# A change to a kernel

A Trainium2 kernel in raw Bass. Each change is traced through the code before it is run; then its result is given, and at the end why.

## The inputs

From the reference program:

~~~python
D_MODEL = 1024
BATCH = 1
SEQ = 256
DEPTH = 2
DEC_BATCH = 1
DEC_SEQ = 256
PAST_LEN = 128
HA = 8
D_NOPE = 64
D_ROPE = 32
D_V = 64
D_CQ = 384
D_C = 256
ROPE_BASE = 10000.0
QB = 128
MLA_SCALE = (D_NOPE + D_ROPE) ** -0.5
HB = 8
KVB = 2
GQ = HB // KVB
HD = 64
WINDOW = 128
WB = 128
WIN_SCALE = HD ** -0.5
NUM_BUCKETS = 32
MAX_DIST = 128
N_GROUPS = 4
EPG = 8
N_EXPERTS = N_GROUPS * EPG
TOP_K = 2
D_EXPERT = 256
MOE_BLK = 256
SPLITS = [D_CQ, D_CQ + D_C, D_CQ + D_C + D_ROPE,
          D_CQ + D_C + D_ROPE + HB * HD,
          D_CQ + D_C + D_ROPE + HB * HD + KVB * HD,
          D_CQ + D_C + D_ROPE + HB * HD + 2 * KVB * HD,
          D_CQ + D_C + D_ROPE + HB * HD + 2 * KVB * HD + D_MODEL]
N_IN = SPLITS[-1] + D_MODEL
EPS = 1e-6
NEG = -1e30
kernel_name = 'hybrid_mla_wingqa_hiermoe_encoder'
_drawn_inputs = setup_inputs
def setup_inputs(seed: int = 0) -> dict:
    key = jax.random.key(seed)
    ks = jax.random.split(key, 24)
    L, D, F, E = DEPTH, D_MODEL, D_EXPERT, N_EXPERTS
    def nrm(k, shape, scale):
        return jax.random.normal(k, shape, jnp.float32) * scale
    return {
        'x_prompt': nrm(ks[0], (BATCH, SEQ, D), 1.0),
        'x_sample': nrm(ks[1], (DEC_BATCH, DEC_SEQ, D), 1.0),
        'rel_bias': nrm(ks[2], (NUM_BUCKETS, HB), 0.5),
        'ln_mix': 1.0 + nrm(ks[3], (L, D), 0.02),
        'w_in': nrm(ks[4], (L, D, N_IN), D ** -0.5),
        'ln_cq': 1.0 + nrm(ks[5], (L, D_CQ), 0.02),
        'ln_ckv': 1.0 + nrm(ks[6], (L, D_C), 0.02),
        'w_uq': nrm(ks[7], (L, D_CQ, HA * (D_NOPE + D_ROPE)), D_CQ ** -0.5),
        'w_ukv': nrm(ks[8], (L, D_C, HA * (D_NOPE + D_V)), D_C ** -0.5),
        'w_oa': nrm(ks[9], (L, HA * D_V, D), (HA * D_V) ** -0.5),
        'sink': nrm(ks[10], (L, HB), 0.5),
        'w_ob': nrm(ks[11], (L, HB * HD, D), (HB * HD) ** -0.5),
        'w_out': nrm(ks[12], (L, D, D), D ** -0.5),
        'ln_ffn': 1.0 + nrm(ks[13], (L, D), 0.02),
        'w_gr': nrm(ks[14], (L, D, N_GROUPS), D ** -0.5),
        'b_gr': nrm(ks[15], (L, N_GROUPS), 0.01),
        'w_er': nrm(ks[16], (L, D, E), D ** -0.5),
        'b_er': nrm(ks[17], (L, E), 0.01),
        'w_gate': nrm(ks[18], (L, E, D, F), D ** -0.5),
        'w_up': nrm(ks[19], (L, E, D, F), D ** -0.5),
        'w_down': nrm(ks[20], (L, E, F, D), F ** -0.5),
        'ln_final': 1.0 + nrm(ks[21], (D,), 0.02),
    }
def setup_inputs(seed=0):
    import zlib
    import numpy as np
    out = dict(_drawn_inputs(seed))
    spreads = {}
    factors = {'ln_mix': 3.139,
     'ln_cq': 4.628,
     'sink': 41.064,
     'b_gr': 11.657,
     'ln_final': 20.648,
     'b_er': 3.184}
    for name, (base, spread) in spreads.items():
        noise = np.random.default_rng([zlib.crc32(name.encode()), seed]).standard_normal(out[name].shape)
        drawn = base * np.exp(spread * noise) if base else spread * noise
        out[name] = __import__('jax').numpy.asarray(drawn.astype(out[name].dtype))
    for name, factor in factors.items():
        out[name] = (out[name] * factor).astype(out[name].dtype)
    return out
~~~

## The kernel

This version passes the check below. Parts that the changes do not touch are left out, as marked.

~~~python
from contextlib import ExitStack
import numpy as np
import concourse.bass as bass
from concourse import mybir
F32 = mybir.dt.float32
F32R = mybir.dt.float32r
I32 = mybir.dt.int32
ALU = mybir.AluOpType
ACT = mybir.ActivationFunctionType
AX = mybir.AxisListType
P = 128
D = 1024
L = 2
S = 256
T = 2 * S
C = T // P
KD = D // P
H = 8
NOPE, ROPE, DV = 64, 32, 64
D_CQ, D_C = 384, 256
KVB, HD = 2, 64
N_IN = 3488
N_TOK = D_CQ + D_C + ROPE
COL_QB = N_TOK
COL_KB = COL_QB + H * HD
COL_VB = COL_KB + KVB * HD
COL_GA = COL_VB + KVB * HD
COL_GB = COL_GA + D
MLA_SCALE = (NOPE + ROPE) ** -0.5
WIN_SCALE = HD ** -0.5
WINDOW = 128
BUCKETS, MAX_DIST = 32, 128
NG, EPG = 4, 8
NE = NG * EPG
F = 256
FC = F // P
EPS = 1e-6
NEG = -1e30
BLK = 64
MAX_PASS = T // BLK
PAIRS = NE // 2
GROUPS = NE // 4
SLOT = 6144
TW = 3 * P
RING = 2 * SLOT
USED = 15
SPLITS = 5 + KD + 4
PARTS = ((D_CQ, N_TOK - D_CQ, 0), (0, D_CQ, 2304), (COL_QB, 256, 5376), (COL_QB + 256, 256, 7424), (COL_KB, 256, 9472))
# ... lines 49 to 57 left out
    half = BUCKETS // 2
# ... lines 59 to 78 left out
def encoder_kernel(nc, x_prompt, x_sample, rel_bias, w_in, ln_cq, ln_ckv, w_uq, w_ukv, w_oa,
# ... lines 80 to 82 left out
    with ctx:
        def sb(name, shape, dt=F32):
            return ctx.enter_context(nc.sbuf_tensor(name, shape, dt))
        def sem(name):
            return ctx.enter_context(nc.semaphore(name))
        bias_by_rel = nc.dram_tensor("bias_by_rel", [H, 4 * P], F32, kind="Internal").ap()
        bias_rows = nc.dram_tensor("bias_rows", [H, P, 4 * P], F32, kind="Internal").ap()
        expert_rows = nc.dram_tensor("expert_rows", [NE * BLK, D], F32, kind="Internal").ap()
        ARENA = 33800
        ring = sb("ring", [P, RING])
        ring_address = nc.sbuf_base - 4 * RING
        arena = sb("arena", [P, ARENA])
        arena_address = nc.sbuf_base - 4 * ARENA
        def place(at, n):
            return ring[:, at:at + n] if at < RING else arena[:, at - RING:at - RING + n]
        def split_place(name, at, n):
            address = ring_address + 4 * at if at < RING else arena_address + 4 * (at - RING)
            return nc.alloc_sbuf_tensor_at(name, [P, n], F32R, offset=address)[:, :]
# ... lines 101 to 117 left out
        def take(n, at=None):
            if at is None:
                at = Place.at
                Place.at += n
            return arena[:, at:at + n], at
        soft, soft_at = take(2 * 4 * 257)
        probT, _ = take(2 * 4 * P * 2)
        hT_, hT_at = take(KD * T)
        bias_, _ = take(H * TW)
        ffn_at = Place.at
        qBT_, qBT_at = take(4 * T)
        kz_, _ = take(4 * T)
        vB_, _ = take(C * P)
        cT_, cT_at = take(5 * T)
        vA_, _ = take(C * H * DV)
        qk_, qk_at = take(8 * T)
        oT_, oT_at = take(2 * 4 * T)
        wq_, wq_at = take(3 * H * P)
        wk_, _ = take(2 * H * NOPE)
        kr4_, _ = take(C * P)
        rope_rows, _ = take(T)
        end_mix = Place.at
        htok_, _ = take(C * D, at=soft_at)
        ctok_, _ = take(C * N_TOK, at=oT_at)
        gates_, _ = take(4 * T, at=soft_at)
        makings, _ = take(4 * T, at=wq_at)
        Place.at = ffn_at
        slots23, slots23_at = take(2 * SLOT)
        xsT_, _ = take(2 * KD * P)
        sel_, _ = take(2 * C * P)
        seltmp_, _ = take(C * P)
        silu_, _ = take(2 * F)
        hid_, _ = take(2 * F)
        hidT_, _ = take(2 * FC * P)
        ysb_, _ = take(2 * D, at=hT_at)
        yg_, _ = take(2 * C * D, at=slots23_at)
        route_, _ = take(1600)
        logitsT, _ = take(T)
        end_ffn = Place.at
        assert max(end_ffn, end_mix) <= ARENA, (end_ffn, end_mix)
        def split_rows(name, at):
            return split_place(name, RING + at, 8 * T).rearrange("p (k t) -> p k t", k=KD)
        hT_in = split_rows("hT_in_high", qk_at), split_rows("hT_in_low", cT_at)
        hT_gate = split_rows("hT_gate_high", qBT_at), split_rows("hT_gate_low", wq_at)
        merged = split_rows("merged_high", cT_at), split_rows("merged_low", qk_at)
        class Weights:
            def __init__(self, name, at, high_at, n, k):
                self.flat = place(at, n)
                self.raw = self.flat.rearrange("p (k n) -> p k n", k=k)
                self.flat_high = split_place(name + "_high", high_at, n)
                self.flat_low = split_place(name + "_low", at, n)
                self.high = self.flat_high.rearrange("p (k n) -> p k n", k=k)
                self.low = self.flat_low.rearrange("p (k n) -> p k n", k=k)
        in_parts = [Weights(f"w_in{i}", PARTS[i][2], RING + high, PARTS[i][1] * KD, KD)
                    for i, high in enumerate((end_ffn, soft_at, wq_at, wq_at + 2048))]
        k_part = Weights("w_k", PARTS[4][2], RING + soft_at + 3 * T * 2, KD * P, KD)
        v_raw = ring[:, PARTS[4][2] + KD * P:PARTS[4][2] + 2 * KD * P].rearrange("p (k n) -> p k n", k=KD)
        CHUNK = 2 * 4 * P + 2 * KD * P
        gate_parts = [Weights(f"w_gates{b}", CHUNK * b + 1024, 2 * CHUNK + 2048 * b, 2048, 2 * KD) for b in range(2)]
        out_parts = [Weights(f"w_out{i}", at, high, 2048, 4) for i, (at, high) in
                     enumerate(((10240, RING + hT_at), (RING + soft_at + 2048, RING + hT_at + 2048), (0, 6144), (3072, 8192)))]
        uq_raw = ring[:, 0:3 * H * 96].rearrange("p (k n) -> p k n", k=3)
        ukv_raw = ring[:, 2304:2304 + 2 * H * P].rearrange("p (k n) -> p k n", k=2)
        soft = soft.rearrange("p (n c k) -> p n c k", n=2, c=4)
        probT = probT.rearrange("p (n b k i q) -> p n b k i q", n=2, b=2, k=2, i=2)
        hT = hT_.rearrange("p (k t) -> p k t", k=KD)
        win_bias = bias_.rearrange("p (h j) -> p h j", h=H)
# ... lines 185 to 191 left out
        oT = oT_.rearrange("p (m k t) -> p m k t", m=2, k=4)
# ... lines 193 to 208 left out
        def route(at, n, w):
            v = route_[:, at:at + C * n]
            return v.rearrange("p (c n) -> p c n", c=C) if w else v
        def stat(at, n):
            return small[:, at:at + n]
# ... lines 214 to 224 left out
        valid, where, srel, wpass, low = (stat(140 + 8 * i, 8).rearrange("p (k c) -> p k c", k=2) for i in range(5))
        most, npf = stat(180, 1), stat(181, 1)
        overs = stat(184, 8)
        bank = [ctx.enter_context(nc.psum_tensor(f"bank{i}", [P, 512], F32)) for i in range(8)]
# ... lines 229 to 231 left out
        bias_ps, bias_sb, bias_out, bias_rows_out, bias_in = (
            sem("bias_ps"), sem("bias_sb"), sem("bias_out"), sem("bias_rows_out"), sem("bias_in"))
        params_in = sem("params_in")
        in_in = [sem(f"in_in{i}") for i in range(5)]
        uq_in, ukv_in = sem("uq_in"), sem("ukv_in")
        chunk_in = [sem("chunk_in0"), sem("chunk_in1")]
        out_in = [sem(f"out_in{i}") for i in range(4)]
        w_high, w_low = sem("w_high"), sem("w_low")
        hT_low_ready, hT_gate_high, hT_gate_low = sem("hT_low_ready"), sem("hT_gate_high"), sem("hT_gate_low")
        dense_used = sem("dense_used")
        wq_built, wk_built = sem("wq_built"), sem("wk_built")
        sumsq_done, root_done = sem("sumsq_done"), sem("root_done")
        h_ready, hT_ps, hT_act, hT_dve = sem("h_ready"), sem("hT_ps"), sem("hT_act"), sem("hT_dve")
# ... lines 245 to 251 left out
        o_ps, oT_done = sem("o_ps"), sem("oT_done")
# ... lines 253 to 273 left out
        HEADS = 2 * H
        NZ, NZ_OUT = 17, 9
        NZ_K = 12
        PROJ_BEFORE = {13: 10}
        PROJ_AFTER = {1: 0, 2: 1, 3: 2, 4: 3, 5: 4, 6: 5, 9: 6, 10: 7, 11: 8, 12: 9, 13: 11}
        N_PARAM = 7
        IN_ORDER = {0: 0, 1: 1, 2: 2, 4: 3, 3: 4}
        def chunk_split(j):
            return 5 + j + (j >= 4) + (j >= 5)
        def out_split(i):
            return (9, 11, 15, 16)[i]
        def z_tile(t):
            if t < 4:
                return ctok[:, t, D_CQ:N_TOK], N_TOK - D_CQ
            if t < 8:
                return ctok[:, t - 4, 0:D_CQ], D_CQ
            if t < NZ_K:
                return qBT[:, t - 8, :], T
            return vB[:, t - NZ_K - 1, :], P
        def cT_bank(t):
            return bank[t if t < 4 else t - 2]
        def z_bank(t):
            return bank[4 + t % 4]
        block = ctx.enter_context(nc.Block())
        @block.sync
        def _(sp):
# ... lines 300 to 309 left out
            with sp.Fori(0, L) as l:
                def rows(w):
                    return w[bass.ds(l, 1)].rearrange("a r n -> (a r) n")
# ... lines 313 to 315 left out
                for i, (col, n, at) in enumerate(PARTS[0:4]):
                    sp.dma_start(in_parts[i].raw, w_in_l[:, :, col:col + n]).then_inc(in_in[i], 16)
                sp.dma_start(k_part.raw, w_in_l[:, :, COL_KB:COL_VB]).then_inc(in_in[4], 16)
                sp.dma_start(v_raw, w_in_l[:, :, COL_VB:COL_GA]).then_inc(in_in[4], 16)
                for dst, src in ((ln_cq_b, ln_cq), (ln_ckv_b, ln_ckv),
                                 (b_router[:, 0:NG], b_gr), (b_router[:, NG:], b_er), (sink_b[:, :], sink)):
                    sp.dma_start(dst, src[bass.ds(l, 1)].broadcast_to([P, src.shape[1]])).then_inc(params_in, 16)
                sp.dma_start(w_router[:, :, 0:NG], rows(w_gr).rearrange("(p k) n -> p k n", k=KD)).then_inc(params_in, 16)
                sp.dma_start(w_router[:, :, NG:], rows(w_er).rearrange("(p k) n -> p k n", k=KD)).then_inc(params_in, 16)
                sp.wait_ge(dense_used, l * USED + 1)
                sp.nop(nofuse=True)
                sp.dma_start(uq_raw, rows(w_uq).rearrange("(k p) n -> p k n", p=P)).then_inc(uq_in, 16)
                sp.dma_start(gain, gains[bass.ds(l * 2 + 1, 1)].broadcast_to([P, D])).then_inc(gain_in, 16)
                sp.wait_ge(dense_used, l * USED + 2)
                sp.nop(nofuse=True)
                sp.dma_start(ukv_raw, rows(w_ukv).rearrange("(k p) n -> p k n", p=P)).then_inc(ukv_in, 16)
                def load_out(i):
                    n, k = i // 2, i % 2
                    sp.dma_start(out_parts[i].raw, rows(w_out).rearrange("(k p) n -> p k n", p=P)[:, 4 * k:4 * k + 4, n * 512:(n + 1) * 512]).then_inc(out_in[i], 16)
                sp.wait_ge(dense_used, l * USED + 5)
                sp.nop(nofuse=True)
                load_out(0)
                for j in range(KD):
                    if j == 0:
                        sp.wait_ge(dense_used, l * USED + 6)
                        sp.nop(nofuse=True)
                        sp.wait_ge(wq_built, l + 1)
# ... lines 343 to 345 left out
                    if j == 2:
                        sp.wait_ge(o_ps, l * H + H)
                        sp.nop(nofuse=True)
                        load_out(1)
                    if j >= 2:
                        sp.wait_ge(dense_used, l * USED + 5 + j)
                        sp.nop(nofuse=True)
                    cols, at = j * P, CHUNK * (j % 2)
                    for i, w in enumerate((w_oa, w_ob)):
                        sp.dma_start(ring[:, at + i * 512:at + (i + 1) * 512].rearrange("p (k n) -> p k n", k=4),
                                     rows(w).rearrange("(k p) n -> p k n", p=P)[:, :, cols:cols + P]).then_inc(chunk_in[j % 2], 16)
                    for i, c0 in enumerate((COL_GA, COL_GB)):
                        sp.dma_start(gate_parts[j % 2].raw[:, i * KD:(i + 1) * KD, :], w_in_l[:, :, c0 + cols:c0 + cols + P]).then_inc(chunk_in[j % 2], 16)
                for i in (2, 3):
                    sp.wait_ge(dense_used, l * USED + 11 + i)
                    sp.nop(nofuse=True)
                    load_out(i)
                def load_pair(e, s, used):
                    if used is not None:
                        sp.wait_ge(gate_up_used, used)
                        sp.nop(nofuse=True)
                    for i in range(2):
                        for m, w in enumerate((w_gate, w_up)):
                            src = w[bass.ds(l, 1), bass.ds(e + i, 1)].rearrange("a b (p k) f -> (a b p) (k f)", k=KD)
                            sp.dma_start(slot[s + i][:, 2048 * m:2048 * (m + 1)], src).then_inc(gate_up_in[s + i], 16)
                    if used is not None:
                        sp.wait_ge(pair_used, used + 1)
                        sp.nop(nofuse=True)
                    for i in range(2):
                        src = w_down[bass.ds(l, 1), bass.ds(e + i, 1)].rearrange("a b (k p) d -> p (a b k) d", p=P)
                        sp.dma_start(slot[s + i][:, 4096:6144].rearrange("p (k d) -> p k d", k=FC), src).then_inc(down_in[s + i], 16)
# ... lines 377 to 406 left out
        def _(pool):
# ... lines 408 to 416 left out
            with pool.Fori(0, L) as l:
# ... lines 418 to 422 left out
                for c in range(C):
                    tok = slice(c * P, (c + 1) * P)
                    pool.wait_ge(hT_act, l * 8 + c + 1)
                    pool.wait_ge(hT_dve, l * 8 + c + 1)
                    pool.tensor_tensor(hT_in[1][:, :, tok], hT[:, :, tok], hT_in[0][:, :, tok], ALU.subtract).then_inc(hT_low_ready, 1)
                with pool.If(l < 1):
                    pool.wait_ge(bias_out, 16)
                    for h in range(H):
                        pool.dma_start(bias_rows[h], bias_by_rel[h:h + 1, :].broadcast_to([P, 4 * P])).then_inc(bias_rows_out, 16)
                    pool.wait_ge(bias_rows_out, 16 * H)
                    for h in range(H):
                        band = bass.AP(bias_rows.tensor, h * P * 4 * P + P - 1, [[4 * P - 1, P], [1, TW]])
                        pool.dma_start(win_bias[:, h, :], band).then_inc(bias_in, 16)
                raw = uq_raw.rearrange("p k (h n) -> p k h n", h=H)
                pool.wait_ge(dense_used, l * USED + 4)
                pool.wait_ge(uq_in, l * 16 + 16)
                pool.nop(nofuse=True)
# ... lines 440 to 480 left out
        def _(act):
# ... lines 482 to 487 left out
            def high_part(part, loaded, count):
                act.wait_ge(loaded, count)
                act.activation(part.flat_high, part.flat, ACT.Copy).then_inc(w_high, 1)
            def norm(ns, chunk_ready, transposed=True, split=False):
                for c in range(C + 1):
                    if c < C:
                        chunk_ready(c)
                        act.activation(htok_flat[:, c, :], x[:, c, :], ACT.Square, accum_out=sumsq[:, c:c + 1])
                        act.drain()
                        act.activation(root[:, c:c + 1], sumsq[:, c:c + 1], ACT.Sqrt, bias=eps, scale=1.0 / D).then_inc(root_done, 1)
                    if transposed and c >= 1:
                        i = 2 * (c - 1)
                        act.wait_ge(hT_ps, ns * 8 + i + 1)
                        copied = act.activation(hT[:, 0:4, (c - 1) * P:c * P],
                                                bank[i % 4][:, :].rearrange("p (k t) -> p k t", k=4), ACT.Copy)
                        if split:
                            copied = act.activation(hT_in[0][:, 0:4, (c - 1) * P:c * P],
                                                    bank[i % 4][:, :].rearrange("p (k t) -> p k t", k=4), ACT.Copy)
                        copied.then_inc(hT_act, 1)
# ... lines 507 to 509 left out
            with act.Fori(0, L) as l:
                def x_ready(c):
                    act.wait_ge(x_in[c], 16)
                    act.wait_ge(layer_done, l * C + c + 1)
# ... lines 514 to 543 left out
                for t in (0, 2, 4):
                    act.wait_ge(cT_ps, l * 6 + t + 1)
                    act.activation(cT[:, t, :], cT_bank(t)[:, :], ACT.Copy).then_inc(cT_act, 1)
                def value_copy(c):
                    act.wait_ge(v_ps, l * C + c + 1)
                    act.activation(vA[:, c, :], bank[4 + c % 3][:, :], ACT.Copy).then_inc(v_done, 1)
                def high_chunk(j):
                    if j >= 2:
                        act.wait_ge(dense_used, l * USED + 5 + j)
                    high_part(gate_parts[j % 2], chunk_in[j % 2], (l * 4 + j // 2 + 1) * 64)
                def proj_copy(t):
                    j, kind = t // 3, t % 3
                    act.wait_ge(proj_ps, l * 12 + t + 1)
                    if kind == 0:
                        act.activation(kh[0:64, j % 2, 0, :], bank[7][0:64, :], ACT.Copy).then_inc(proj_act, 1)
                    elif kind == 1:
                        act.activation(qh[0:64, j % 2, 0, :], bank[7][0:64, :], ACT.Copy).then_inc(proj_act, 1)
                    else:
                        act.activation(qh[64:128, j % 2, 1, :], bank[7][64:128, :], ACT.Copy).then_inc(proj_act, 1)
                for n in range(HEADS + 3):
                    if 2 <= n < HEADS + 2:
                        m = n - 2
                        act.wait_ge(probT_ps, l * HEADS + m + 1)
                        for b in range(2):
                            act.activation(probT[:, m % 2, b].rearrange("p k i q -> p (k i q)"), bank[4 + b][:, :], ACT.Copy)
                        act.drain().then_inc(probT_done, 1)
                    if n >= 4 and n % 2 == 0:
                        m = (n - 4) // 2
                        act.wait_ge(o_ps, l * H + m + 1)
                        act.activation(oT[:, 1 - m // 4, m % 4, :], bank[6][:, :], ACT.Copy).then_inc(oT_done, 1)
                    if n > HEADS:
                        high_chunk(n - HEADS - 1)
                    if n in PROJ_BEFORE:
                        proj_copy(PROJ_BEFORE[n])
                    if n < HEADS:
                        act.wait_ge(negmax_ready, l * HEADS + n + 1)
                        if n >= 2:
                            act.wait_ge(probT_ps, l * HEADS + n - 1)
                        if n >= 4:
                            act.wait_ge(rowinv_ready, l * HEADS + n - 3)
                        for c in range(C):
                            b, i = c // 2, c % 2
# ... lines 586 to 599 left out
                for j in range(KD):
                    if 1 <= j < KD - 1:
                        high_chunk(j + 1)
                    if j == KD - 1:
                        high_part(out_parts[2], out_in[2], l * 16 + 16)
                    act.wait_ge(merge_ps, l * KD + j + 1)
                    if j >= 2:
                        act.wait_ge(merge_done, l * KD + j - 1)
                    for m in range(2):
                        g = act.activation(gates[:, j % 2, m, :], bank[4 * (j % 2) + 2 + m][:, :], ACT.Sigmoid)
                    g.then_inc(gate_done, 1)
                    if j in (2, 3):
                        act.wait_ge(hT_gate_low, l + 1)
                        high_part(out_parts[j - 2], out_in[j - 2], l * 16 + 16)
                high_part(out_parts[3], out_in[3], l * 16 + 16)
                norm(l * 2 + 1, lambda c: act.wait_ge(x_mixed, l * 8 + 5 + c))
                act.wait_ge(logitsT_ps, l + 1)
                act.activation(logitsT[0:NG + NE, :], bank[4][0:NG + NE, :], ACT.Copy).then_inc(logitsT_done, 1)
                act.wait_ge(gshift_ready, l + 1)
                act.activation(route(160, NG, 1), route(144, NG, 1), ACT.Exp)
                act.activation(ratio, low[:, 0, :], ACT.Exp).then_inc(gexp_done, 1)
                act.wait_ge(passes_ready, l + 1)
                act.nop(nofuse=True)
                n_pass = act.value_load(passes[0:1, 0:1], min_val=1, max_val=MAX_PASS)
                def copy_xs(n, done, i):
                    act.wait_ge(xs_ps, done * 2 + i + 2)
                    act.activation(xsT[:, n, 4 * i:4 * i + 4, :], bank[i][:, :].rearrange("p (k s) -> p k s", k=4), ACT.Copy).then_inc(xs_done, 1)
                with act.Fori(0, n_pass):
                    seen = act.snap(passes_before)
# ... lines 629 to 650 left out
        def _(dve):
# ... lines 652 to 658 left out
            def norm_chunk(ns, c, perm=True):
                dve.wait_ge(root_done, ns * 4 + c + 1)
                dve.reciprocal(rstd[:, c:c + 1], root[:, c:c + 1])
                dve.drain()
                src, w, dst = x[:, c, :], gain, htok_flat[:, c, :]
                if perm:
                    src, w = (v.rearrange("p (n k) -> p k n", k=KD) for v in (src, w))
                    dst = htok[:, c]
                dve.scalar_tensor_tensor(out=dst, in0=src, scalar=rstd[:, c:c + 1], in1=w,
                                         op0=ALU.mult, op1=ALU.mult).then_inc(h_ready if perm else final_ready, 1)
            def norm_evac(ns, c, split=False):
                i = 2 * c + 1
                dve.wait_ge(hT_ps, ns * 8 + i + 1)
                copied = dve.tensor_copy(hT[:, 4:8, c * P:(c + 1) * P], bank[i % 4][:, :].rearrange("p (k t) -> p k t", k=4))
                if split:
                    copied = dve.tensor_copy(hT_in[0][:, 4:8, c * P:(c + 1) * P], bank[i % 4][:, :].rearrange("p (k t) -> p k t", k=4))
                copied.then_inc(hT_dve, 1)
            def low_part(l, order, part):
                dve.wait_ge(w_high, l * SPLITS + order + 1)
                dve.tensor_tensor(part.flat_low, part.flat, part.flat_high, ALU.subtract).then_inc(w_low, 1)
            def step(ins):
                dve.drain()
                return ins
# ... lines 682 to 685 left out
            with dve.Fori(0, L) as l:
# ... lines 687 to 741 left out
                def proj_copy(t):
                    j, kind = t // 3, t % 3
                    dve.wait_ge(proj_ps, l * 12 + t + 1)
                    if kind == 0:
                        dve.tensor_copy(kh[64:128, j % 2, 1, :], bank[7][64:128, :]).then_inc(proj_dve, 1)
                    elif kind == 1:
                        dve.tensor_tensor(qh[64:128, j % 2, 0, :], bank[7][64:128, :], rope_rows[64:128, :], ALU.mult).then_inc(proj_dve, 1)
                    else:
                        dve.tensor_tensor(qh[0:64, j % 2, 1, :], bank[7][0:64, :], rope_rows[0:64, :], ALU.mult).then_inc(proj_dve, 1)
                for n in range(HEADS + 1):
                    if n >= 1:
                        m = n - 1
                        dve.wait_ge(exp_done, l * HEADS + m + 1)
                        if m >= 2:
                            dve.wait_ge(prob_ready, l * HEADS + m - 1)
                        dve.reciprocal(rowinv[:, m % 2, :], rowsum[:, m % 4, :]).then_inc(rowinv_ready, 1)
                    if n in PROJ_BEFORE:
                        proj_copy(PROJ_BEFORE[n])
                    if n < HEADS:
                        dve.wait_ge(scores_ps, l * HEADS + n + 1)
                        if n >= 2:
                            dve.wait_ge(probT_ps, l * HEADS + n - 1)
                        mx = rowmax[:, n % 2, :]
                        if n < H:
# ... lines 766 to 778 left out
                            dve.tensor_scalar(negmax[:, n % 2, :], mx, -MLA_SCALE, None, ALU.mult).then_inc(negmax_ready, 1)
                    if n in PROJ_AFTER:
                        proj_copy(PROJ_AFTER[n])
                low_part(l, chunk_split(0), gate_parts[0])
                dve.wait_ge(hT_gate_high, l * 4 + 4)
                dve.wait_ge(proj_ps, l * 12 + 12)
                dve.tensor_tensor(hT_gate[1], hT, hT_gate[0], ALU.subtract).then_inc(hT_gate_low, 1)
                low_part(l, chunk_split(1), gate_parts[1])
                for j in range(KD):
                    if 1 <= j < KD - 1:
                        low_part(l, chunk_split(j + 1), gate_parts[(j + 1) % 2])
                    if j == KD - 1:
                        low_part(l, out_split(2), out_parts[2])
                    dve.wait_ge(gate_done, l * KD + j + 1)
                    for m in range(2):
                        dve.tensor_tensor(gates[:, j % 2, m, :], gates[:, j % 2, m, :], bank[4 * (j % 2) + m][:, :], ALU.mult)
                    dve.drain()
                    both_ = gates[:, j % 2, 0, :]
                    step(dve.tensor_tensor(both_, both_, gates[:, j % 2, 1, :], ALU.add))
                    step(dve.tensor_copy(merged[0][:, j, :], both_))
                    dve.tensor_tensor(merged[1][:, j, :], both_, merged[0][:, j, :], ALU.subtract).then_inc(merge_done, 1)
                    if j in (2, 3):
                        low_part(l, out_split(j - 2), out_parts[j - 2])
                low_part(l, out_split(3), out_parts[3])
                dve.wait_ge(gain_in, l * 32 + 32)
                for o in range(8):
# ... lines 805 to 820 left out
                def wide(v, n):
                    return v.unsqueeze(2).broadcast_to([P, C, n])
                def pick(values, top, one, n):
                    step(dve.tensor_reduce(top, values, AX.X, ALU.max))
                    step(dve.tensor_tensor(one, values, wide(top, n), ALU.is_ge))
                    step(dve.scalar_tensor_tensor(out=one, in0=one, scalar=-1000.0, in1=iota[:, 0:n].unsqueeze(1).broadcast_to([P, C, n]),
                                                  op0=ALU.mult, op1=ALU.add))
                    step(dve.tensor_reduce(c1, one, AX.X, ALU.min))
                    step(dve.tensor_tensor(one, one, wide(c1, n), ALU.is_equal))
# ... lines 830 to 863 left out
                def select(n, sels_before):
                    dve.wait_ge(xs_ps, sels_before * 2 + 1)
                    io = iota.unsqueeze(1).broadcast_to([P, C, P])
                    dve.tensor_tensor(sel[:, n], io, srel[:, 0, :].unsqueeze(2).broadcast_to([P, C, P]), ALU.is_equal)
                    step(dve.tensor_tensor(seltmp, io, srel[:, 1, :].unsqueeze(2).broadcast_to([P, C, P]), ALU.is_equal))
                    dve.tensor_tensor(sel[:, n], sel[:, n], seltmp, ALU.add).then_inc(sel_ready, 1)
                    step(dve.tensor_scalar(srel, srel, -float(P), None, ALU.add))
                def combine(passes_done, done):
                    for c in range(C):
                        for k in range(2):
                            m = k * C + c
                            dve.wait_ge(yg_in[m], passes_done * 16)
                            dve.scalar_tensor_tensor(out=x[:, c, :], in0=yg[:, m, :], scalar=wpass[:, k, c:c + 1], in1=x[:, c, :],
                                                     op0=ALU.mult, op1=ALU.add).then_inc(yg_used, 1)
                            dve.drain()
                        if done is not None:
                            dve.drain().then_inc(done, 1)
# ... lines 881 to 913 left out
        def _(pe):
# ... lines 915 to 920 left out
            def mm(out, lhsT, rhs, first, last):
                return pe.matmul(out, lhsT, rhs, start=first, stop=last)
            def mm3(out, a, b, first, last):
                mm(out, a[0], b[1], first, False)
                mm(out, a[1], b[0], False, False)
                return mm(out, a[0], b[0], False, last)
            def norm_transposes(ns, c):
                for i in (2 * c, 2 * c + 1):
                    half = i % 2
                    pe.wait_ge(h_ready, ns * 4 + c + 1)
                    if i >= 4:
                        pe.wait_ge((hT_act, hT_dve)[half], ns * 4 + i // 2 - 1)
                    for k in range(4):
                        t = pe.transpose(bank[i % 4][:, k * P:(k + 1) * P], htok[:, c, 4 * half + k, :], ident)
                    t.then_inc(hT_ps, 1)
# ... lines 936 to 938 left out
            with pe.Fori(0, L) as l:
                for c in range(C):
                    norm_transposes(l * 2, c)
                for t in range(NZ):
# ... lines 943 to 968 left out
                    if t in (3, 7, 9, 11, NZ - 1):
                        pe.drain().then_inc(dense_used, 1)
                pe.wait_ge(c_ready, l + 1)
                for t in range(6):
# ... lines 973 to 978 left out
                pe.wait_ge(z_act, l * NZ_OUT + NZ_OUT)
                pe.wait_ge(z_dve, l * NZ_OUT + NZ_OUT)
                pe.wait_ge(kz_zero, l + 1)
                pe.wait_ge(bias_in, 16 * H)
                ukv = ukv_raw.rearrange("p k (h n) -> p k h n", h=H)
                def value_rows(c):
                    if c == 3:
                        pe.wait_ge(v_done, l * C + 1)
                    for k in range(2):
                        m = mm(bank[4 + c % 3][:, :], cT[:, 3 + k, c * P:(c + 1) * P], ukv[:, k, :, NOPE:NOPE + DV], k == 0, k == 1)
                    m.then_inc(v_ps, 1)
                def project(t):
                    j, kind = t // 3, t % 3
                    if t >= 1:
                        pe.wait_ge(proj_act, l * 12 + t)
                        pe.wait_ge(proj_dve, l * 12 + t)
                    if kind == 0:
                        for k in range(2):
                            m = mm(bank[7][:, :], wk[:, k, j * P:(j + 1) * P], cT[:, 3 + k, :], k == 0, k == 1)
                    else:
                        for k in range(3):
                            m = mm(bank[7][:, :], wq[:, k, 2 * j + kind - 1, :], cT[:, k, :], k == 0, k == 2)
                    m.then_inc(proj_ps, 1)
                for n in range(HEADS + 3):
# ... lines 1003 to 1055 left out
                    if n == 1:
                        value_rows(2)
                        value_rows(3)
                        pe.drain().then_inc(dense_used, 1)
                        pe.wait_ge(v_done, l * C + C)
                pe.wait_ge(oT_done, l * H + H)
                for j in range(KD):
                    half = j % 2
                    pe.wait_ge(chunk_in[half], (l * 4 + j // 2 + 1) * 64)
                    if j >= 2:
                        pe.wait_ge(merge_done, l * KD + j - 1)
                    for m in range(2):
                        at = CHUNK * half + m * 512
                        wo = ring[:, at:at + 512].rearrange("p (k n) -> p k n", k=4)
                        for k in range(4):
                            mm(bank[4 * half + m][:, :], wo[:, k, :], oT[:, m, k, :], k == 0, k == 3)
                    if j == 0:
                        pe.wait_ge(hT_gate_low, l + 1)
                    pe.wait_ge(w_low, l * SPLITS + chunk_split(j) + 1)
                    w = gate_parts[half]
                    for m in range(2):
                        for k in range(KD):
                            last = mm3(bank[4 * half + 2 + m][:, :], (w.high[:, m * KD + k, :], w.low[:, m * KD + k, :]),
                                       [h[:, k, :] for h in hT_gate], k == 0, k == KD - 1)
                    last.then_inc(merge_ps, 1)
                    pe.drain().then_inc(dense_used, 1)
                pe.wait_ge(merge_done, l * KD + KD - 1)
                def route_chunk(c):
                    pe.wait_ge(hT_act, l * 8 + 5 + c)
                    pe.wait_ge(hT_dve, l * 8 + 5 + c)
                    for k in range(KD):
                        m = mm(bank[4][0:NG + NE, c * P:(c + 1) * P], w_router[:, k, :], hT[:, k, c * P:(c + 1) * P], k == 0, k == KD - 1)
                    return m
                def out_product(i, c, first, last):
                    n, half = i // 2, i % 2
                    w = out_parts[i]
                    for k in range(4):
                        m = mm3(bank[4 * n + c][:, :], [f[:, 4 * half + k, c * P:(c + 1) * P] for f in merged],
                                (w.high[:, k, :], w.low[:, k, :]), first and k == 0, last and k == 3)
                    return m
                pe.wait_ge(w_low, l * SPLITS + out_split(0) + 1)
                for c in range(C):
                    out_product(0, c, True, False)
                pe.wait_ge(merge_done, l * KD + KD)
                pe.wait_ge(w_low, l * SPLITS + out_split(1) + 1)
                for c in range(C):
                    out_product(1, c, False, True).then_inc(out_ps, 1)
                pe.wait_ge(w_low, l * SPLITS + out_split(3) + 1)
                for c in range(C):
                    out_product(2, c, True, False)
                    out_product(3, c, False, True).then_inc(out_ps, 1)
                    if c == C - 1:
                        pe.drain().then_inc(dense_used, 1)
                    if c >= 1:
                        norm_transposes(l * 2 + 1, c - 1)
# ... lines 1111 to 1129 left out
                def gather(n, before, i):
                    if i == 0:
                        pe.wait_ge(sel_ready, before + 1)
                    pe.wait_ge(xs_done, before * 2 + i + 1)
                    for k in range(4 * i, 4 * i + 4):
                        for c in range(C):
                            m = mm(bank[i][:, (k % 4) * P:(k % 4 + 1) * P], htok[:, c, k, :], sel[:, n, c, :], c == 0, c == C - 1)
                    m.then_inc(xs_ps, 1)
# ... lines 1138 to 1176 left out
_INS = ["x_prompt", "x_sample", "rel_bias", "w_in", "ln_cq", "ln_ckv", "w_uq", "w_ukv", "w_oa", "sink",
        "w_ob", "w_out", "w_gr", "b_gr", "w_er", "b_er", "w_gate", "w_up", "w_down"]
def kernel(**inputs):
# ... lines 1180 to 1185 left out
    args = [nc.dram_tensor(n, a.shape, mybir.dt.from_np(a.dtype), kind="ExternalInput").ap() for n, a in arrays.items()]
    for n in ("y_prompt", "y_sample"):
        args.append(nc.dram_tensor(n, [1, S, D], F32, kind="ExternalOutput").ap())
# ... lines 1189 to 1192 left out
~~~

## The check

Each version is built for the chip and then run in the instruction-level simulator with its race detector on. The run must end, and the outputs must be finite and agree with the reference within bounds. A version can fail by a data race, a semaphore race, a deadlock, NaN or inf, wrong values, a read of memory that it has not written, or a refusal by the build. The simulator fills memory that was never written with NaN and refuses most reads of bytes that still belong to an earlier tile.

## Change 1, to the kernel above

~~~diff
--- before.py
+++ after.py
@@ -123,18 +123,18 @@
         soft, soft_at = take(2 * 4 * 257)
         probT, _ = take(2 * 4 * P * 2)
         hT_, hT_at = take(KD * T)
-        bias_, _ = take(H * TW)
+        bias_, bias_at = take(H * TW)
         ffn_at = Place.at
         qBT_, qBT_at = take(4 * T)
         kz_, _ = take(4 * T)
-        vB_, _ = take(C * P)
+        vB_, vB_at = take(C * P)
         cT_, cT_at = take(5 * T)
         vA_, _ = take(C * H * DV)
         qk_, qk_at = take(8 * T)
         oT_, oT_at = take(2 * 4 * T)
         wq_, wq_at = take(3 * H * P)
         wk_, _ = take(2 * H * NOPE)
-        kr4_, _ = take(C * P)
+        kr4_, kr4_at = take(C * P)
         rope_rows, _ = take(T)
         end_mix = Place.at
         htok_, _ = take(C * D, at=soft_at)
@@ -173,9 +173,12 @@
         k_part = Weights("w_k", PARTS[4][2], RING + soft_at + 3 * T * 2, KD * P, KD)
         v_raw = ring[:, PARTS[4][2] + KD * P:PARTS[4][2] + 2 * KD * P].rearrange("p (k n) -> p k n", k=KD)
         CHUNK = 2 * 4 * P + 2 * KD * P
-        gate_parts = [Weights(f"w_gates{b}", CHUNK * b + 1024, 2 * CHUNK + 2048 * b, 2048, 2 * KD) for b in range(2)]
+        chunk_parts = [Weights(f"w_chunk{b}", 2 * CHUNK * b, 2 * CHUNK * b + CHUNK, CHUNK, 8 + 2 * KD) for b in range(2)]
         out_parts = [Weights(f"w_out{i}", at, high, 2048, 4) for i, (at, high) in
-                     enumerate(((10240, RING + hT_at), (RING + soft_at + 2048, RING + hT_at + 2048), (0, 6144), (3072, 8192)))]
+                     enumerate(((0, 2048), (RING + soft_at + 2048, RING + hT_at), (RING + hT_at + 2048, 4096), (2 * CHUNK, 2 * CHUNK + 2048)))]
+        high_at = [bias_at + i * T for i in range(6)] + [kr4_at, vB_at]
+        oT_high = [[split_place(f"oT_high{m}{k}", RING + high_at[4 * m + k], T) for k in range(4)] for m in range(2)]
+        oT_low_all = split_place("oT_low", RING + oT_at, 8 * T).rearrange("p (m k t) -> p m k t", m=2, k=4)
         uq_raw = ring[:, 0:3 * H * 96].rearrange("p (k n) -> p k n", k=3)
         ukv_raw = ring[:, 2304:2304 + 2 * H * P].rearrange("p (k n) -> p k n", k=2)
         soft = soft.rearrange("p (n c k) -> p n c k", n=2, c=4)
@@ -236,6 +239,7 @@
         uq_in, ukv_in = sem("uq_in"), sem("ukv_in")
         chunk_in = [sem("chunk_in0"), sem("chunk_in1")]
         out_in = [sem(f"out_in{i}") for i in range(4)]
+        oTw_split, oT_low_ready = sem("oTw_split"), sem("oT_low_ready")
         w_high, w_low = sem("w_high"), sem("w_low")
         hT_low_ready, hT_gate_high, hT_gate_low = sem("hT_low_ready"), sem("hT_gate_high"), sem("hT_gate_low")
         dense_used = sem("dense_used")
@@ -279,9 +283,9 @@
         N_PARAM = 7
         IN_ORDER = {0: 0, 1: 1, 2: 2, 4: 3, 3: 4}
         def chunk_split(j):
-            return 5 + j + (j >= 4) + (j >= 5)
+            return 5 + j + (j >= 5)
         def out_split(i):
-            return (9, 11, 15, 16)[i]
+            return (14, 10, 15, 16)[i]
         def z_tile(t):
             if t < 4:
                 return ctok[:, t, D_CQ:N_TOK], N_TOK - D_CQ
@@ -332,9 +336,6 @@
                 def load_out(i):
                     n, k = i // 2, i % 2
                     sp.dma_start(out_parts[i].raw, rows(w_out).rearrange("(k p) n -> p k n", p=P)[:, 4 * k:4 * k + 4, n * 512:(n + 1) * 512]).then_inc(out_in[i], 16)
-                sp.wait_ge(dense_used, l * USED + 5)
-                sp.nop(nofuse=True)
-                load_out(0)
                 for j in range(KD):
                     if j == 0:
                         sp.wait_ge(dense_used, l * USED + 6)
@@ -347,17 +348,20 @@
                         sp.wait_ge(o_ps, l * H + H)
                         sp.nop(nofuse=True)
                         load_out(1)
+                        sp.wait_ge(hT_gate_low, l + 1)
+                        sp.nop(nofuse=True)
+                        load_out(2)
                     if j >= 2:
                         sp.wait_ge(dense_used, l * USED + 5 + j)
                         sp.nop(nofuse=True)
-                    cols, at = j * P, CHUNK * (j % 2)
+                    cols = j * P
                     for i, w in enumerate((w_oa, w_ob)):
-                        sp.dma_start(ring[:, at + i * 512:at + (i + 1) * 512].rearrange("p (k n) -> p k n", k=4),
+                        sp.dma_start(chunk_parts[j % 2].raw[:, 4 * i:4 * i + 4, :],
                                      rows(w).rearrange("(k p) n -> p k n", p=P)[:, :, cols:cols + P]).then_inc(chunk_in[j % 2], 16)
                     for i, c0 in enumerate((COL_GA, COL_GB)):
-                        sp.dma_start(gate_parts[j % 2].raw[:, i * KD:(i + 1) * KD, :], w_in_l[:, :, c0 + cols:c0 + cols + P]).then_inc(chunk_in[j % 2], 16)
-                for i in (2, 3):
-                    sp.wait_ge(dense_used, l * USED + 11 + i)
+                        sp.dma_start(chunk_parts[j % 2].raw[:, 8 + i * KD:8 + (i + 1) * KD, :], w_in_l[:, :, c0 + cols:c0 + cols + P]).then_inc(chunk_in[j % 2], 16)
+                for i in (0, 3):
+                    sp.wait_ge(dense_used, l * USED + 13 + i // 3)
                     sp.nop(nofuse=True)
                     load_out(i)
                 def load_pair(e, s, used):
@@ -430,9 +434,9 @@
                     for h in range(H):
                         pool.dma_start(bias_rows[h], bias_by_rel[h:h + 1, :].broadcast_to([P, 4 * P])).then_inc(bias_rows_out, 16)
                     pool.wait_ge(bias_rows_out, 16 * H)
-                    for h in range(H):
-                        band = bass.AP(bias_rows.tensor, h * P * 4 * P + P - 1, [[4 * P - 1, P], [1, TW]])
-                        pool.dma_start(win_bias[:, h, :], band).then_inc(bias_in, 16)
+                for h in range(H):
+                    band = bass.AP(bias_rows.tensor, h * P * 4 * P + P - 1, [[4 * P - 1, P], [1, TW]])
+                    pool.dma_start(win_bias[:, h, :], band).then_inc(bias_in, 16)
                 raw = uq_raw.rearrange("p k (h n) -> p k h n", h=H)
                 pool.wait_ge(dense_used, l * USED + 4)
                 pool.wait_ge(uq_in, l * 16 + 16)
@@ -550,7 +554,7 @@
                 def high_chunk(j):
                     if j >= 2:
                         act.wait_ge(dense_used, l * USED + 5 + j)
-                    high_part(gate_parts[j % 2], chunk_in[j % 2], (l * 4 + j // 2 + 1) * 64)
+                    high_part(chunk_parts[j % 2], chunk_in[j % 2], (l * 4 + j // 2 + 1) * 64)
                 def proj_copy(t):
                     j, kind = t // 3, t % 3
                     act.wait_ge(proj_ps, l * 12 + t + 1)
@@ -561,6 +565,8 @@
                     else:
                         act.activation(qh[64:128, j % 2, 1, :], bank[7][64:128, :], ACT.Copy).then_inc(proj_act, 1)
                 for n in range(HEADS + 3):
+                    if n == HEADS:
+                        high_chunk(0)
                     if 2 <= n < HEADS + 2:
                         m = n - 2
                         act.wait_ge(probT_ps, l * HEADS + m + 1)
@@ -570,9 +576,15 @@
                     if n >= 4 and n % 2 == 0:
                         m = (n - 4) // 2
                         act.wait_ge(o_ps, l * H + m + 1)
-                        act.activation(oT[:, 1 - m // 4, m % 4, :], bank[6][:, :], ACT.Copy).then_inc(oT_done, 1)
-                    if n > HEADS:
-                        high_chunk(n - HEADS - 1)
+                        act.activation(oT[:, 1 - m // 4, m % 4, :], bank[6][:, :], ACT.Copy)
+                        if m >= 4:
+                            act.activation(oT_high[0][m - 4], bank[6][:, :], ACT.Copy)
+                        act.drain().then_inc(oT_done, 1)
+                    if H + 2 <= n < H + 6:
+                        m = n - H - 2
+                        act.activation(oT_high[1][m], oT[:, 1, m, :], ACT.Copy).then_inc(oTw_split, 1)
+                    if n == HEADS + 2:
+                        high_chunk(1)
                     if n in PROJ_BEFORE:
                         proj_copy(PROJ_BEFORE[n])
                     if n < HEADS:
@@ -600,17 +612,18 @@
                 for j in range(KD):
                     if 1 <= j < KD - 1:
                         high_chunk(j + 1)
-                    if j == KD - 1:
-                        high_part(out_parts[2], out_in[2], l * 16 + 16)
                     act.wait_ge(merge_ps, l * KD + j + 1)
                     if j >= 2:
                         act.wait_ge(merge_done, l * KD + j - 1)
                     for m in range(2):
                         g = act.activation(gates[:, j % 2, m, :], bank[4 * (j % 2) + 2 + m][:, :], ACT.Sigmoid)
                     g.then_inc(gate_done, 1)
-                    if j in (2, 3):
+                    if j == 3:
                         act.wait_ge(hT_gate_low, l + 1)
-                        high_part(out_parts[j - 2], out_in[j - 2], l * 16 + 16)
+                        high_part(out_parts[1], out_in[1], l * 16 + 16)
+                    if j == KD - 2:
+                        high_part(out_parts[0], out_in[0], l * 16 + 16)
+                        high_part(out_parts[2], out_in[2], l * 16 + 16)
                 high_part(out_parts[3], out_in[3], l * 16 + 16)
                 norm(l * 2 + 1, lambda c: act.wait_ge(x_mixed, l * 8 + 5 + c))
                 act.wait_ge(logitsT_ps, l + 1)
@@ -748,7 +761,16 @@
                         dve.tensor_tensor(qh[64:128, j % 2, 0, :], bank[7][64:128, :], rope_rows[64:128, :], ALU.mult).then_inc(proj_dve, 1)
                     else:
                         dve.tensor_tensor(qh[0:64, j % 2, 1, :], bank[7][0:64, :], rope_rows[0:64, :], ALU.mult).then_inc(proj_dve, 1)
+                def low_output(m):
+                    if m < 4:
+                        dve.wait_ge(oTw_split, l * 4 + m + 1)
+                    else:
+                        dve.wait_ge(oT_done, l * H + m + 1)
+                    dve.tensor_tensor(oT_low_all[:, 1 - m // 4, m % 4, :], oT[:, 1 - m // 4, m % 4, :], oT_high[1 - m // 4][m % 4],
+                                      ALU.subtract).then_inc(oT_low_ready, 1)
                 for n in range(HEADS + 1):
+                    if H + 3 <= n < H + 7:
+                        low_output(n - H - 3)
                     if n >= 1:
                         m = n - 1
                         dve.wait_ge(exp_done, l * HEADS + m + 1)
@@ -779,16 +801,16 @@
                             dve.tensor_scalar(negmax[:, n % 2, :], mx, -MLA_SCALE, None, ALU.mult).then_inc(negmax_ready, 1)
                     if n in PROJ_AFTER:
                         proj_copy(PROJ_AFTER[n])
-                low_part(l, chunk_split(0), gate_parts[0])
                 dve.wait_ge(hT_gate_high, l * 4 + 4)
                 dve.wait_ge(proj_ps, l * 12 + 12)
                 dve.tensor_tensor(hT_gate[1], hT, hT_gate[0], ALU.subtract).then_inc(hT_gate_low, 1)
-                low_part(l, chunk_split(1), gate_parts[1])
+                low_part(l, chunk_split(0), chunk_parts[0])
+                for m in range(4, 8):
+                    low_output(m)
+                low_part(l, chunk_split(1), chunk_parts[1])
                 for j in range(KD):
                     if 1 <= j < KD - 1:
-                        low_part(l, chunk_split(j + 1), gate_parts[(j + 1) % 2])
-                    if j == KD - 1:
-                        low_part(l, out_split(2), out_parts[2])
+                        low_part(l, chunk_split(j + 1), chunk_parts[(j + 1) % 2])
                     dve.wait_ge(gate_done, l * KD + j + 1)
                     for m in range(2):
                         dve.tensor_tensor(gates[:, j % 2, m, :], gates[:, j % 2, m, :], bank[4 * (j % 2) + m][:, :], ALU.mult)
@@ -797,8 +819,11 @@
                     step(dve.tensor_tensor(both_, both_, gates[:, j % 2, 1, :], ALU.add))
                     step(dve.tensor_copy(merged[0][:, j, :], both_))
                     dve.tensor_tensor(merged[1][:, j, :], both_, merged[0][:, j, :], ALU.subtract).then_inc(merge_done, 1)
-                    if j in (2, 3):
-                        low_part(l, out_split(j - 2), out_parts[j - 2])
+                    if j == 3:
+                        low_part(l, out_split(1), out_parts[1])
+                    if j == KD - 2:
+                        low_part(l, out_split(0), out_parts[0])
+                        low_part(l, out_split(2), out_parts[2])
                 low_part(l, out_split(3), out_parts[3])
                 dve.wait_ge(gain_in, l * 32 + 32)
                 for o in range(8):
@@ -979,7 +1004,7 @@
                 pe.wait_ge(z_act, l * NZ_OUT + NZ_OUT)
                 pe.wait_ge(z_dve, l * NZ_OUT + NZ_OUT)
                 pe.wait_ge(kz_zero, l + 1)
-                pe.wait_ge(bias_in, 16 * H)
+                pe.wait_ge(bias_in, (l + 1) * (16 * H))
                 ukv = ukv_raw.rearrange("p k (h n) -> p k h n", h=H)
                 def value_rows(c):
                     if c == 3:
@@ -1064,19 +1089,20 @@
                     pe.wait_ge(chunk_in[half], (l * 4 + j // 2 + 1) * 64)
                     if j >= 2:
                         pe.wait_ge(merge_done, l * KD + j - 1)
-                    for m in range(2):
-                        at = CHUNK * half + m * 512
-                        wo = ring[:, at:at + 512].rearrange("p (k n) -> p k n", k=4)
-                        for k in range(4):
-                            mm(bank[4 * half + m][:, :], wo[:, k, :], oT[:, m, k, :], k == 0, k == 3)
                     if j == 0:
                         pe.wait_ge(hT_gate_low, l + 1)
                     pe.wait_ge(w_low, l * SPLITS + chunk_split(j) + 1)
-                    w = gate_parts[half]
+                    w = chunk_parts[half]
                     for m in range(2):
                         for k in range(KD):
-                            last = mm3(bank[4 * half + 2 + m][:, :], (w.high[:, m * KD + k, :], w.low[:, m * KD + k, :]),
-                                       [h[:, k, :] for h in hT_gate], k == 0, k == KD - 1)
+                            i = 8 + m * KD + k
+                            mm3(bank[4 * half + 2 + m][:, :], (w.high[:, i, :], w.low[:, i, :]), [h[:, k, :] for h in hT_gate], k == 0, k == KD - 1)
+                    if j == 0:
+                        pe.wait_ge(oT_low_ready, l * H + H)
+                    for m in range(2):
+                        for k in range(4):
+                            i = 4 * m + k
+                            last = mm3(bank[4 * half + m][:, :], (w.high[:, i, :], w.low[:, i, :]), (oT_high[m][k], oT_low_all[:, m, k, :]), k == 0, k == 3)
                     last.then_inc(merge_ps, 1)
                     pe.drain().then_inc(dense_used, 1)
                 pe.wait_ge(merge_done, l * KD + KD - 1)
@@ -1097,7 +1123,6 @@
                 for c in range(C):
                     out_product(0, c, True, False)
                 pe.wait_ge(merge_done, l * KD + KD)
-                pe.wait_ge(w_low, l * SPLITS + out_split(1) + 1)
                 for c in range(C):
                     out_product(1, c, False, True).then_inc(out_ps, 1)
                 pe.wait_ge(w_low, l * SPLITS + out_split(3) + 1)
~~~

### Trace

1. Hunks in order.
- `take`: names `bias_at`, `vB_at`, `kr4_at`; no layout change.
- `chunk_parts`: ring raw 0..3072, high 3072..6144; raw 6144..9216, high 9216..12288 (`RING` = 12288). `out_parts`: part 0 ring raw 0..2048, high 2048..4096; part 1 raw `soft_at+2048`, high `hT_at`; part 2 raw `hT_at+2048`, high ring 4096..6144; part 3 ring raw 6144..8192, high 8192..10240. `oT_high` lies on `bias_`, `kr4_`, `vB_`; `oT_low_all` on `oT_`.
- New semaphores `oTw_split`, `oT_low_ready`; new `chunk_split`, `out_split`.
- Sync: early `load_out(0)` removed, `load_out(2)` at j=2, parts 0 and 3 after the loop.
- Pool: `win_bias` reloaded in every layer.
- ACT: `high_chunk` moved, `oT_high` copies, new `high_part` order.
- DVE: `low_output`, new `low_part` order.
- PE: `bias_in` count, `mm3` on `oT`, one `w_low` wait removed.

2. Do the split indices match issue order? ACT after indices 0..4: chunk 0 (5, n=16), chunk 1 (6, n=18), chunks 2, 3, 4 (7, 8, 9 at j=1..3), out 1 (10, end of j=3), chunks 5, 6, 7 (11, 12, 13), out 0 (14), out 2 (15), out 3 (16). `chunk_split` gives 5..9, 11, 12, 13 and `out_split` is (14, 10, 15, 16). DVE issues in the same order, and the total is 17 = `SPLITS`. The removed `out_split(1)` wait (w_low ≥ 11) is covered by the `out_split(0)` wait (≥ 15).

3. Can the new waits form a cycle? `dense_used` reaches 5 after the z loop, 6 at n=1, 7+j after chunk j. `load_out(0)` waits for 13, which is PE chunk 6; that needs `merge_done` 5 and w_low 13. ACT takes `out_in[0]` after `gate_done` of j=6. PE chunk 7 needs w_low 14, issued by DVE at the start of j=6, before its wait for out 0. Sync at j=2 waits on `hT_gate_low`, which DVE gives ahead of `low_part` of chunk 0. ACT `high_chunk(0)` at n=16 needs the j=0 loads, which wait for `dense_used` 6 and `wq_built`, both early. DVE `low_output(0..3)` at n=11..14 needs `oTw_split` from ACT n=10..13, and ACT n=10 needs only `negmax_ready` 11 from DVE n=10. No cycle appears.

4. Counts. `oTw_split` gets 4 per layer against `l * 4 + m + 1`; `oT_low_ready` gets 8 against `l * H + H`; `oT_done` gets 8, now on a drain. Part 0 overwrites ring 0..4096 after chunk 6, the last user of half 0; part 3 waits for 14, after chunk 7. `load_out(2)` overwrites the upper half of `hT` after `hT_gate_low`, whose subtract waited for `hT_gate_high`.

5. Arena offsets from `soft_at` = 0: soft 0..2056, probT ..4104, hT ..8200, bias 8200..11272, qBT ..13320, kz ..15368, vB 15368..15880, cT ..18440, vA ..20488, qk ..24584, oT ..28680, wq 28680..31752, wk ..32776, kr4 32776..33288, rope_rows ..33800. `high_at` puts `oT_high[0][0..3]` at bias 0..2048, `oT_high[1][0..1]` at bias 2048..3072, `oT_high[1][2]` on kr4, `oT_high[1][3]` on vB.

6. Is `win_bias` dead when `oT_high` is written? m=0..3 goes to `oT[:, 1]`, the `w_ob` side, so the window heads are n=0..7. `oT_high[1][0]` is written at n=10, after ACT waited on `negmax_ready` 10 at n=9 and on `probT_ps` 9 at n=10. Those follow the DVE and PE work of heads 0..7. The readers of `win_bias` are left out. For vB, the write at n=13 follows `o_ps` ≥ 5 at n=12, and the window products are m=0..3, so it is ordered.

7. Does kr4 collide with `hT_gate[1]`? `hT_gate` low is `split_rows("hT_gate_low", wq_at)`, of length 8·T = 4096: 28680..32776. It ends where kr4 begins, so the two are disjoint. `hT_gate[0]` spans qBT_at..+4096 = 11272..15368 and ends where vB begins. `merged[0]` at cT_at covers 15880..19976 and `merged[1]` covers 20488..24584; neither touches `oT_high`. `makings` covers wq_at..+2048. The readers of kr4 are left out; the projections run until n=13, while the kr4 write is at n=12, and `project` reads only `wk`, `wq`, `cT`.

8. Do the wider chunks overwrite live ring data? Chunk 0 raw is the same range as before. Its high part, 3072..6144, covers `ukv_raw` (2304..4352), read by `value_rows` before `dense_used` 6 and by the builder of `wk`; the extra waits at lines 343 to 345 are left out. Old chunk 1 raw already needed that range after j=0's waits, and ACT writes it after `chunk_in[0]`, hence after those waits, provided they belong to j=0. Chunk 1 raw 6144..9216 covers `in_parts` 2 and 3, released at `dense_used` 3 and 4. Its high part covers `k_part` and `v_raw`, released at 5.

9. Is the new `win_bias` load ordered after layer 0's use of those bytes? In layer 1 Pool issues `pool.dma_start(win_bias[:, h, :], band)` after waiting on `hT_act` and `hT_dve` at `l * 8 + c + 1`. Each `norm` increments `hT_act` once per chunk: 4 for the mix norm, 4 for the ffn norm, so 8 per layer. The wait for 9..12 follows layer 1's first norm copies, which wait on `hT_ps` from PE transposes issued after layer 0's `mm3` reads of `oT_high`. The Trainium skill, "PSUM — Partial Sum Buffer", states that matmuls start and complete in program order. That closes the write-after-read. The `bias_rows` source is ordered by `bias_rows_out` in layer 0. `bias_` lies below `ffn_at`, and `ysb_`, placed at `hT_at`, ends before it, so the expert phase leaves it alone.

10. Is `bias_in` unambiguous? PE waits for 128, then 256; the second batch is issued only after PE passed the first wait, by the chain in step 9.

11. Same-engine neighbours. ACT reads `oT[:, 1, m]` at n=10+m; it was written at n=4+2m with a drain after it. For m=3 the write is at n=10 and the read at n=13. DVE's in-place subtract on `oT[:, 1, m]` follows `oTw_split`; for m ≥ 4 it follows `oT_done`, after both bank 6 copies drained. PE reads both parts after `oT_low_ready` 8. Banks 0 and 1 at j=0 are now written later than before. ACT's high write of part 1 into `hT_at` keeps its `hT_gate_low` wait. Part 2's high at 4096..6144 follows `merge_ps` of chunk 6, the last instruction that reads chunk 0's high.

12. Slot reuse: DVE's `low_part` of chunk j−2 precedes PE's `w_low` wait, and so precedes the `dense_used` that frees the reload. The new F32R operands in `mm3` come from ACT copies and DVE subtracts into float32r views.

13. No printed line shows a fault. The riskiest new access is the layer 1 DMA into `win_bias` over `oT_high`, closed by `pool.wait_ge(hT_act, l * 8 + c + 1)`. Next comes the write over kr4, whose readers are left out. The forecast is a pass, with a data race as the residual risk.

Verdict before the run: it passes the check (chance of passing: 66 in 100).

### Result

The version failed with a data race.

~~~text
RaceCondition: Single-core race (core 0)
WRITE(arena) without proper synchronization with prior op READ(w_out2_low_74) which is PE instruction #1426, but this WRITE is only synchronized with PE instructions through #1425.
Prior Instruction I-4339 :  PE Matmult out=[dt.float32@bank6_set:[[512, 128], [1, 512]]] in=[dt.float32r@w_out2_low_74_set:[[2048, 128], [1, 512]], dt.float32r@merged_high_53_set+256:[[4096, 128], [1, 128]]] start_tensor_calc=True stop_tensor_calc=False tile_size=(128, 128) tile_position=(0, 0) 
Current Instruction I-2212 : DVE TensorCopy wait:S[hT_ps]>=R[DVE_tmp_2209] out=[dt.float32@arena_set+6152:[[33800, 128], [512, 4], [1, 128]]] in=[dt.float32@bank1_set:[[512, 128], [1, 512]]]  update:S[hT_dve]++1
~~~

## Trying a fix

PE #1426, the prior READ, is `mm3`'s first product in `out_product(2, 2, True, False)`: bank6 is `4 * n + c`, merged_high +256 is token chunk 2. The current WRITE is DVE's `norm_evac` of chunk 0 into `hT[:, 4:8]`, at arena 4104 + 2048 = 6152. The change placed `out_parts[2]` low there, at `RING + hT_at + 2048`. PE issues `norm_transposes(l * 2 + 1, 0)` after `out_product(3, 1)`, so `hT_ps` orders DVE only through #1425, while token chunks 2 and 3 still need part 2. Weights in `hT` must be finished with before that loop. Parts 0 and 1 are; part 3 lies in the ring. Exchanging the places and load times of parts 0 and 2 suffices, and keeps the transposes interleaved.

~~~diff
--- before.py
+++ after.py
@@ -176,5 +176,5 @@
         chunk_parts = [Weights(f"w_chunk{b}", 2 * CHUNK * b, 2 * CHUNK * b + CHUNK, CHUNK, 8 + 2 * KD) for b in range(2)]
         out_parts = [Weights(f"w_out{i}", at, high, 2048, 4) for i, (at, high) in
-                     enumerate(((0, 2048), (RING + soft_at + 2048, RING + hT_at), (RING + hT_at + 2048, 4096), (2 * CHUNK, 2 * CHUNK + 2048)))]
+                     enumerate(((RING + hT_at + 2048, 4096), (RING + soft_at + 2048, RING + hT_at), (0, 2048), (2 * CHUNK, 2 * CHUNK + 2048)))]
         high_at = [bias_at + i * T for i in range(6)] + [kr4_at, vB_at]
         oT_high = [[split_place(f"oT_high{m}{k}", RING + high_at[4 * m + k], T) for k in range(4)] for m in range(2)]
@@ -351,5 +351,5 @@
                         sp.wait_ge(hT_gate_low, l + 1)
                         sp.nop(nofuse=True)
-                        load_out(2)
+                        load_out(0)
                     if j >= 2:
                         sp.wait_ge(dense_used, l * USED + 5 + j)
@@ -361,6 +361,6 @@
                     for i, c0 in enumerate((COL_GA, COL_GB)):
                         sp.dma_start(chunk_parts[j % 2].raw[:, 8 + i * KD:8 + (i + 1) * KD, :], w_in_l[:, :, c0 + cols:c0 + cols + P]).then_inc(chunk_in[j % 2], 16)
-                for i in (0, 3):
-                    sp.wait_ge(dense_used, l * USED + 13 + i // 3)
+                for i in (2, 3):
+                    sp.wait_ge(dense_used, l * USED + 11 + i)
                     sp.nop(nofuse=True)
                     load_out(i)
~~~

All reads of parts 0 and 1 precede the transposes on PE, so `hT_ps` now covers every weight read in `hT`. Part 2 in ring 0..4096 loads at count 13, part 3 at 14, as their places did before. The split order (14, 10, 15, 16) and the totals stay. Remaining risk: the left-out first expert load must wait for part 2's last read, likely at count 15, and layer 1's `win_bias` reload may hide another race. Chance of passing: 82 in 100.

The patched version passed the check.

The passing run confirms the exchange of parts 0 and 2, and the forecast's two residual risks did not show; the patched version was not run on a chip. The patch cures the fault: no weight lying in `hT` is read after the first transposes. It gives up the early load of part 2, which now waits for chunk 6, while part 0 loads early. The three hunks were not tested apart.

## Why change 1 failed

A semaphore raised by a PE matmul or transpose covers PE's work up to that instruction, not later reads; the code and the message show this. Before the change only the high halves of parts 0 and 1 lay in `hT`, and part 2 was in the ring.

A chip would be exposed too (not run). The Trainium skill, "Trainium Architecture — The Big Picture", states that engines synchronize only through semaphores, so normalised activations can replace the low weights before chunks 2 and 3 read them.

The trace in hindsight. Step 1 recorded "part 2 raw `hT_at+2048`". Step 4 closed it with "`load_out(2)` overwrites the upper half of `hT` after `hT_gate_low`". That tests only the earlier readers of `hT`, and it assumes `hT` stays unwritten until part 2's last read.

No step visited the PE loop that alternates output products with `norm_transposes`, nor `norm_evac`, which refills `hT`. The loop and the body of `norm_evac` are printed; DVE's call of it in the ffn norm lies in left-out lines, and the message shows that write. Running c=1 and c=2 by hand against step 5's offsets shows the overlap.

Step 13's "No printed line shows a fault" is false, and the riskiest access was not the `win_bias` load. The split indices of step 2 and the offsets of step 5 recount correctly.

To carry over. When a change places a weight buffer on the bytes of another tensor, check both ends of the loan: the owner's last use before the load, and the owner's next write against the borrower's last use. Where a loop interleaves the borrower's matmuls with the work that refills the owner, run two trips by hand.
